# A change to a kernel

A Trainium2 kernel in raw Bass. Each change is traced through the code before it is run; then its result is given, and at the end why.

## The inputs

From the reference program:

~~~python
D_MODEL = 1024
BATCH = 1
SEQ = 256
DEPTH = 2
CTX_LEN = 256
GRID_W = 64
EPS = 1e-6
ROPE_BASE = 10000.0
Q_BLOCK = 128
MLA_HEADS = 4
MLA_Q_RANK = 256
MLA_KV_RANK = 128
MLA_NOPE_DIM = 128
MLA_ROPE_DIM = 64
MLA_V_DIM = 128
GLA_HEADS = 4
GLA_DK = 64
GLA_DV = 128
GLA_GATE_RANK = 16
GLA_TAU = 16.0
GLA_CHUNK = 64
DIFF_HEADS = 8
DIFF_DIM = 64
FFN_DIM = 2816
N_EXPERTS = 8
TOP_K = 2
EXPERT_DIM = 3584
MOE_BLOCK = 128
N_EVEN = (DEPTH + 1) // 2
N_ODD = DEPTH // 2
IN_A_SIZES = (MLA_Q_RANK, MLA_KV_RANK, MLA_ROPE_DIM,
              GLA_HEADS * GLA_DK, GLA_HEADS * GLA_DK, GLA_HEADS * GLA_DV, GLA_HEADS * GLA_DV,
              GLA_GATE_RANK, GLA_GATE_RANK)
IN_A_DIM = sum(IN_A_SIZES)
MIX_A_DIM = MLA_HEADS * MLA_V_DIM + GLA_HEADS * GLA_DV
MIX_C_DIM = DIFF_HEADS * 2 * DIFF_DIM
kernel_name = 'hybrid_mla_gla_diffattn_moe_dit'
~~~

The reference program's inputs, by name, type and shape:

~~~text
x: float32 [1, 256, 1024]
c: float32 [1, 1024]
ctx: float32 [1, 256, 1024]
c_ctx: float32 [1024]
w_mod: float32 [2, 1024, 6144]
b_mod: float32 [2, 6144]
g_pre_mix: float32 [2, 1024]
g_post_mix: float32 [2, 1024]
g_pre_ffn: float32 [2, 1024]
g_post_ffn: float32 [2, 1024]
w_in_a: float32 [1, 1024, 2016]
mla_g_q: float32 [1, 256]
mla_w_uq: float32 [1, 256, 768]
mla_g_kv: float32 [1, 128]
mla_w_ukv: float32 [1, 128, 1024]
gla_w_gate_f: float32 [1, 16, 256]
gla_b_gate_f: float32 [1, 256]
gla_w_gate_b: float32 [1, 16, 256]
gla_b_gate_b: float32 [1, 256]
gla_g_out: float32 [1, 128]
w_out_a: float32 [1, 1024, 1024]
w_qkv_c: float32 [1, 1024, 3072]
diff_lq1: float32 [1, 64]
diff_lk1: float32 [1, 64]
diff_lq2: float32 [1, 64]
diff_lk2: float32 [1, 64]
diff_g_out: float32 [1, 128]
w_out_c: float32 [1, 1024, 1024]
ffn_w_gate: float32 [1, 1024, 2816]
ffn_w_up: float32 [1, 1024, 2816]
ffn_w_down: float32 [1, 2816, 1024]
moe_w_router: float32 [1, 1024, 8]
moe_w_gate: float32 [1, 8, 1024, 3584]
moe_w_up: float32 [1, 8, 1024, 3584]
moe_w_down: float32 [1, 8, 3584, 1024]
~~~

## The kernel

This version passes the check below. Parts that the changes do not touch are left out, as marked.

~~~python
import math
from contextlib import ExitStack
import numpy as np
import concourse.bass as bass
from concourse import mybir
D, T_CTX, T_LAT = 1024, 256, 256
T = T_CTX + T_LAT
KT = D // 128
TT = T // 128
EPS = 1e-6
MLA_H, Q_RANK, KV_RANK, NOPE, ROPE, VD = 4, 256, 128, 128, 64, 128
MLA_SCALE = (NOPE + ROPE) ** -0.5
# ... lines 13 to 16 left out
DIFF_SCALE = DIFF_D ** -0.5
# ... lines 18 to 38 left out
PARAM, PARAM_W = columns(
# ... lines 40 to 45 stand in the diff
        split.append(len(pieces))
        linear(label, src, index, KT, c0, c1, last)
    def linear(label, src, index, rows, c0, c1, last):
        kmax = PIECE // (c1 - c0)
        n = -(-rows // kmax)
        step = -(-rows // n)
        where[label] = []
        for k0 in range(0, rows, step):
# ... lines 54 to 68 stand in the diff
    split_linear("gq", "w_in_a", 0, COLS_A["gq"], COLS_A["gk"], ("gq", 1))
# ... lines 70 to 82 left out
    tiles.extend(("qr", p) for p in range(2))
    tiles.extend(("kn", h) for h in range(4))
# ... lines 85 to 104 stand in the diff
        split_linear(("fu", n), "ffn_w_up", 0, 256 * n, 256 * n + 256, ("u", 2 * n + 1))
        tiles.extend([("g", 2 * n), ("g", 2 * n + 1), ("u", 2 * n), ("u", 2 * n + 1)])
# ... lines 107 to 114 stand in the diff
        tiles.extend([("qk", 2 * n), ("qk", 2 * n + 1)])
    for n in range(4):
        split_linear(("v1", n), "w_qkv_c", 0, 2048 + 256 * n, 2304 + 256 * n, ("v1", 3, n // 2))
# ... lines 118 to 127 stand in the diff
    tiles.extend([("pos", 0), ("pos", 1), "cnt"])
    return pieces, where, {name: i for i, name in enumerate(tiles)}, split
def pipelined(scores, probs, outs, units):
    steps = []
    for u in range(2):
        steps += scores(u)
    for u in range(units):
        if u + 2 < units:
            steps += scores(u + 2)
        if u % 2 == 0 and u:
            steps.append(outs(u // 2 - 1))
# ... lines 139 to 144 stand in the diff
    return pipelined(lambda u: [("s1", u), ("s2", u)], lambda u: ("dT", u), lambda g: ("do", g), DIFF_H * 2)
def expert_order():
    steps, at = [], 0
    for c in range(EC):
        for kind in "gu":
# ... lines 150 to 159 left out
def vector_order():
    after = {}
    for c in range(EC):
        before = piece_of("d", c - 1) + 1 if c else piece_of("u", 0) + 1
        after.setdefault(min(piece_of("u", c) + 3, PER_EXPERT - 1), []).append(("hidden", c))
        after.setdefault(min(before + 2, PER_EXPERT - 1), []).append(("transposed", c))
    steps = []
# ... lines 167 to 172 left out
def build(nc, stream, const_dram, param_dram, x_dram, out_dram):
# ... lines 174 to 178 left out
    with ctx:
        def sb(name, width, dt=f32):
            return ctx.enter_context(nc.sbuf_tensor(name, [128, width], dt))
        A_ = sb("AREA", 15360 + SPLITS * PIECE)
        area_end = nc.sbuf_base
        X_ = sb("X", KT * T)
        H_ = sb("H", KT * T)
# ... lines 186 to 190 left out
        MOD_ = sb("MOD", 2 * 48 * 2)
        COEF_ = sb("COEF", 2 * 4 * 16)
        SC_ = sb("SC", 16)
        SMALL = sb("SMALL", 64)
        STAT = sb("STAT", 96)
        MROW = sb("MROW", 512)
# ... lines 197 to 210 left out
        def view(t, start, *shape):
            n = int(np.prod(shape))
            v = t[:, start:start + n]
            if len(shape) == 2:
                v = v.rearrange("p (a b) -> p a b", b=shape[1])
            if len(shape) == 3:
                v = v.rearrange("p (a b c) -> p a b c", b=shape[1], c=shape[2])
            return v
        X, H = view(X_, 0, KT, T), view(H_, 0, KT, T)
        MOD = view(MOD_, 0, 2 * 48, 2)
        SC = view(SC_, 0, KT, 2)
        COEF = view(COEF_, 0, 8, 8, 2)
        def const(name):
            return C[:, CONST[name][0]:CONST[name][1]]
        def param(name, a=0, b=None):
            s, e = PARAM[name]
            return PR[:, s + a:(e if b is None else s + b)]
        IDENT, ONES, ROT = const("ident"), const("ones"), const("rot")
# ... lines 229 to 231 left out
        m0 = 8192
        CQ, CKV, KR = view(A_, m0, 2, T), A_[:, m0 + 1024:m0 + 1536], A_[:, m0 + 1536:m0 + 2048]
        QN, KN = view(A_, m0 + 2048, 4, T), view(A_, m0 + 4096, 4, T)
        QR, V = view(A_, m0 + 6144, 2, T), view(A_, m0 + 7168, TT, 512)
# ... lines 236 to 242 stand in the diff
        EX, AA = view(A_, m0 + 2048, 2, 2 * T), view(A_, m0 + 4096, 2, 2 * T)
        ATT = view(A_, m0 + 6144, 4, T)
# ... lines 245 to 275 left out
        def sem(name):
            if name not in made:
                made[name] = ctx.enter_context(nc.semaphore(name))
            return made[name]
# ... lines 280 to 282 left out
        def bank(name):
            return PS[:, tile_no[name] % BANKS, :]
        def wait_written(eng, name):
            eng.wait_ge(written, tile_no[name] + 1)
        def wait_drained(eng, name):
            eng.wait_ge(drained[tile_no[name] % BANKS], tile_no[name] // BANKS + 1)
        def drained_by(ins, name):
            ins.then_inc(drained[tile_no[name] % BANKS], 1)
# ... lines 291 to 298 left out
        def weight(label, kt):
            for n, k0, k1, cols in where[label]:
                if k0 <= kt < k1:
                    return slot(n)[:, (kt - k0) * cols:(kt - k0 + 1) * cols]
        def wait_weight(eng, label, kt):
            for n, k0, k1, cols in where[label]:
                if k0 == kt:
                    wait_piece(eng, n)
# ... lines 307 to 345 left out
        def _(pe):
            def claim(name):
                n = tile_no[name]
                if n >= BANKS:
                    pe.wait_ge(drained[n % BANKS], n // BANKS)
                return PS[:, n % BANKS, :]
            def done(ins, name):
                written_so_far[0] += 1
                assert tile_no[name] + 1 == written_so_far[0], name
                ins.then_inc(written, 1)
            written_so_far = [0]
            def mm(out, lhsT, rhs, start, stop):
                return nc.tensor.matmul(out, lhsT, rhs, start=start, stop=stop)
            def linear(name, label, cols, rhs, n, first, rows=KT, ready=None):
                b = claim(name)
                for kt in range(rows):
                    if first:
                        wait_weight(pe, label, kt)
                    if ready is not None:
                        ready(kt)
                    w = weight(label, kt)[:, cols[0]:cols[1]]
                    i = mm(b[0:cols[1] - cols[0], 0:n], w, rhs(kt), kt == 0, kt == rows - 1)
                done(i, name)
# ... lines 369 to 391 left out
            def split_token_major(stage, names, labels):
                bs = [claim(name) for name in names]
                for half, label in enumerate(labels):
                    wait_split(label)
                    for t, name in enumerate(names):
                        for kt in range(KT):
                            i = three(bs[t][:, 256 * half:256 * half + 256],
                                      split_x(stage, kt, 128 * t, 128 * t + 128), split_weight(label, kt, 0, 256),
# ... lines 400 to 423 stand in the diff
                    ready(k)
                    i = mm(b[:, 0:n], ONES, sq(k), k == 0, k == tiles - 1)
                done(i, name)
            def norm_sum(i, sq, n):
                sum_squares(("ss", i), sq, n, KT,
# ... lines 429 to 435 stand in the diff
                    pe.wait_ge(sem("h_ready"), KT * stage + kt + 1)
# ... lines 437 to 470 left out
            for t in range(TT):
                b = claim(("gx", t))
                for d in range(2):
# ... lines 474 to 479 stand in the diff
            for t in range(TT):
                wait_drained(pe, ("v", t))
            pe.wait_ge(sem("mla_roped"), 3)
            for kind, u in mla_steps():
# ... lines 484 to 496 left out
                else:
                    wait_drained(pe, ("pT", 2 * u))
                    wait_drained(pe, ("pT", 2 * u + 1))
# ... lines 500 to 524 left out
                wait_drained(pe, ("gk", m))
# ... lines 526 to 531 stand in the diff
                    for k in range(2):
# ... lines 533 to 535 left out
            for d in range(2):
                for lv in range(6):
                    pe.wait_ge(sem("level_ready"), 6 * d + lv + 1)
# ... lines 539 to 544 stand in the diff
            for d in range(2):
                for p in range(2):
                    for r in range(2):
                        b = claim(("U", d, p, r))
                        for t in range(TT):
                            for hh in range(2):
                                i = mm(b[64 * hh:64 * hh + 64, 128 * t:128 * t + 128],
                                       KHT[64 * r:64 * r + 64, TT * d + t, 128 * p + 64 * hh:128 * p + 64 * hh + 64],
# ... lines 553 to 558 stand in the diff
            for h in range(GLA_H):
# ... lines 560 to 579 left out
            for m in range(8):
                def y_ready(kt):
                    if kt < 4:
                        wait_drained(pe, ("o", 2 * kt + 1))
                    else:
# ... lines 585 to 593 stand in the diff
                    split_linear(1, ("f" + x, n), [((x, 2 * n + j), pair[j]) for j in range(2)], first=(x, n) == ("g", 0))
# ... lines 595 to 602 stand in the diff
                             first=n == QK_ORDER[0])
# ... lines 604 to 614 left out
            for kind, u in diff_steps():
# ... lines 616 to 627 left out
                else:
                    wait_drained(pe, ("dT", 2 * u))
                    wait_drained(pe, ("dT", 2 * u + 1))
                    b = claim(("do", u))
# ... lines 632 to 643 stand in the diff
                b = claim(("lg", t))
# ... lines 645 to 745 left out
        def _(act):
# ... lines 747 to 751 left out
            act.dma_start(C[:], const_dram).then_inc(sem("const_loaded"), 16)
# ... lines 753 to 765 stand in the diff
            def root_of(name, n, w):
                wait_written(act, name)
                root(bank(name)[:, 0:w], n)
            def squares(src, dst, lo, hi, ready=None):
                for j in range(4):
                    if ready is not None:
                        ready(j)
# ... lines 773 to 779 stand in the diff
                        act.wait_ge(sem("x_scaled"), 4 * stage + kt // 2 + 1)
                    for s in streams:
                        h = H[:, kt, 256 * s:256 * s + 256]
                        i = nc.scalar.activation(h, h, ACT.Identity, scale=COEF[:, 4 * layer + which, kt, s:s + 1],
                                                 bias=MOD[:, 48 * layer + 8 * seg + kt, s:s + 1])
# ... lines 785 to 789 left out
            def input_high(stage, kt):
                act.wait_ge(sem("h_ready"), KT * stage + kt + 1)
                nc.scalar.activation(HH[stage][:, kt, :], H[:, kt, :], ACT.Copy).then_inc(sem("h_hi"), 1)
            def split(k):
# ... lines 794 to 796 left out
                nc.scalar.activation(high(k)[:, 0:w], slot(split_pieces[k])[:, 0:w],
                                     ACT.Copy).then_inc(sem("high_made"), 1)
            def copy_out(name, dst, src=None, func=ACT.Copy, **kw):
                wait_written(act, name)
# ... lines 801 to 807 stand in the diff
# ... lines 808 to 816 left out
            drained_by(nc.scalar.activation(KR[64:128, :], bank("kr")[0:64, :], ACT.Copy), "kr")
# ... lines 818 to 839 left out
            def attend(steps):
                for kind, u in steps:
                    if kind == "s":
                        keys = (2 if u % TT < 2 else 4) * 128
                        act.wait_ge(sem("mla_max"), u + 1)
                        if u >= 3:
                            wait_written(act, ("pT", u - 3))
                        drained_by(nc.scalar.activation(PB[:, u % 3, 0:keys], bank(("s", u))[:, 0:keys], ACT.Exp,
                                                        bias=STAT[:, u:u + 1], scale=MLA_SCALE,
                                                        accum_out=STAT[:, 32 + u:33 + u]), ("s", u))
                    elif kind == "pT":
                        n = 2 if u % TT < 2 else 4
                        g, q = u // 2, u % 2
                        if g >= 2:
                            wait_written(act, ("o", g - 2))
                        copy_out(("pT", u), PT[:, g % 2, 0:n, 128 * q:128 * q + 128],
                                 bank(("pT", u))[:, 0:128 * n].rearrange("p (k q) -> p k q", q=128))
                    elif kind in ("s1", "s2"):
                        j = kind == "s2"
                        act.wait_ge(sem("diff_max"), 2 * u + j + 1)
                        if u >= 3:
                            wait_written(act, ("dT", u - 3))
                        drained_by(nc.scalar.activation((E2 if j else E1)[:, u % 3, :], bank((kind, u)), ACT.Exp,
                                                        bias=STAT[:, 16 * j + u:16 * j + u + 1], scale=DIFF_SCALE,
                                                        accum_out=STAT[:, 32 + 16 * j + u:33 + 16 * j + u]), (kind, u))
                    elif kind == "dT":
                        g, q = u // 2, u % 2
                        if g >= 2:
                            wait_written(act, ("do", g - 2))
                        copy_out(("dT", u), PT1[:, g % 2, :, 128 * q:128 * q + 128],
                                 bank(("dT", u)).rearrange("p (k q) -> p k q", q=128))
                    elif kind == "do":
# ... lines 872 to 882 stand in the diff
            for d in range(2):
# ... lines 884 to 889 left out
# ... lines 890 to 901 stand in the diff
# ... lines 902 to 906 left out
# ... lines 907 to 918 stand in the diff
# ... lines 919 to 921 left out
            for n in range(FT // 2):
                for m in (2 * n, 2 * n + 1):
                    wait_written(act, ("g", m))
                    drained_by(nc.scalar.activation(FF[:, m, :], bank(("g", m)), ACT.Silu), ("g", m))
# ... lines 926 to 930 left out
# ... lines 931 to 943 stand in the diff
            split(k0 + 2)
            for i, n in enumerate(QK_ORDER):
# ... lines 946 to 950 left out
# ... lines 951 to 956 stand in the diff
                copy_out(("yc", m), YO1[:, m, :], bank(("yc", m))[:, 0:256])
# ... lines 958 to 963 stand in the diff
# ... lines 964 to 969 left out
            def expert(e, blocks):
                def split(q):
# ... lines 972 to 975 left out
                    nc.scalar.activation(HI[:, q % SPLITS * PIECE:(q % SPLITS + 1) * PIECE], slot(n),
                                         ACT.Copy).then_inc(sem("hi_made"), 1)
# ... lines 978 to 980 left out
                nc.scalar.activation(XH[:, 0:1024 * blocks], banks(0, 2 * blocks), ACT.Copy).then_inc(sem("x_hi"), 1)
                for kind, c in vector_order():
# ... lines 983 to 992 left out
                    elif kind == "transposed":
                        act.wait_ge(sem("hidden_T"), EC * e + c + 1)
                        nc.scalar.activation(by_block(HTH, blocks), PS[:, 2:2 + blocks, :],
                                             ACT.Copy).then_inc(sem("ht_hi"), 1)
                act.wait_ge(sem("piece_used"), PER_EXPERT * e + PER_EXPERT)
                nc.scalar.activation(YS[:, 0:1024 * blocks], banks(4, 2 * blocks), ACT.Copy).then_inc(sem("y_copied"), 1)
# ... lines 999 to 1008 left out
        def _(dve):
            count = {}
            V_ = nc.vector
            def do(ins, name="dve_step"):
                count[name] = count.get(name, 0) + 1
                ins.then_inc(sem(name), 1)
                dve.wait_ge(sem(name), count[name])
# ... lines 1016 to 1036 stand in the diff
                drain(V_.reciprocal(out, bank(name)[:, 0:width]), name)
            def scaled(i, src, lo, hi, stage=None):
                w = hi - lo
                rstd(("ss", i), RST[:, 0:w], D, w)
                for j in range(4):
# ... lines 1042 to 1044 left out
                    V_.tensor_tensor(H[:, 2 * j:2 * j + 2, lo:hi], src[:, 2 * j:2 * j + 2, lo:hi],
                                     RST[:, 0:w].unsqueeze(1).to_broadcast([128, 2, w]),
                                     ALU.mult).then_inc(sem("x_scaled"), 1)
# ... lines 1048 to 1059 left out
            def residual(i, y, layer, which, streams, ready="x_ready"):
                w = 256 * len(streams)
                if i is not None:
                    rstd(("ss", i), RST[:, 0:w], D, w)
# ... lines 1064 to 1070 stand in the diff
                        ins = V_.scalar_tensor_tensor(x, y[:, kt, 256 * n:256 * n + 256],
# ... lines 1072 to 1078 left out
            for a, b, name, f in ((0, 2, "g_q", math.sqrt(Q_RANK)), (2, 3, "g_kv", math.sqrt(KV_RANK)),
                                  (3, 4, "g_gla", math.sqrt(DV)), (4, 5, "g_diff", math.sqrt(2 * DIFF_D) * (1.0 - LAM_INIT))):
                do(V_.tensor_scalar(SMALL[:, a:b], param(name), f, None, ALU.mult))
# ... lines 1082 to 1089 stand in the diff
                split(k)
# ... lines 1091 to 1097 left out
            for d, name in enumerate(("af", "ab")):
                wait_written(dve, name)
                drain(V_.tensor_copy(AF[0:16, d, :], bank(name)[0:16, :]), name)
            for p in range(2):
                wait_written(dve, ("qr", p))
                drain(V_.tensor_copy(QR[:, p, :], bank(("qr", p))), ("qr", p))
            for t in range(TT):
                wait_written(dve, ("v", t))
                drain(V_.tensor_copy(V[:, t, :], bank(("v", t))), ("v", t))
# ... lines 1107 to 1114 left out
            def attend(steps):
                for kind, u in steps:
                    if kind == "s":
                        keys = (2 if u % TT < 2 else 4) * 128
                        wait_written(dve, ("s", u))
                        do(V_.reduce_max(STAT[:, u:u + 1], bank(("s", u))[:, 0:keys], axis=AX.X))
                        do(V_.tensor_scalar(STAT[:, u:u + 1], STAT[:, u:u + 1], -MLA_SCALE, None, ALU.mult), "mla_max")
                    elif kind == "pT":
                        keys = (2 if u % TT < 2 else 4) * 128
                        wait_drained(dve, ("s", u))
                        do(V_.reciprocal(STAT[:, 32 + u:33 + u], STAT[:, 32 + u:33 + u]))
                        do(V_.tensor_scalar(PB[:, u % 3, 0:keys], PB[:, u % 3, 0:keys], STAT[:, 32 + u:33 + u], None,
                                            ALU.mult), "probs")
                    elif kind == "o":
                        wait_written(dve, ("o", u))
                        drain(V_.tensor_copy(H[:, u // 2, 256 * (u % 2):256 * (u % 2) + 256], bank(("o", u))[:, 0:256]),
                              ("o", u))
                    elif kind in ("s1", "s2"):
                        j = kind == "s2"
                        c = 16 * j + u
                        wait_written(dve, (kind, u))
                        do(V_.reduce_max(STAT[:, c:c + 1], bank((kind, u)), axis=AX.X))
                        do(V_.tensor_scalar(STAT[:, c:c + 1], STAT[:, c:c + 1], -DIFF_SCALE, None, ALU.mult), "diff_max")
                    elif kind == "dT":
                        wait_drained(dve, ("s1", u))
                        wait_drained(dve, ("s2", u))
                        do(V_.reciprocal(STAT[:, 32 + u:33 + u], STAT[:, 32 + u:33 + u]))
                        do(V_.reciprocal(STAT[:, 48 + u:49 + u], STAT[:, 48 + u:49 + u]))
                        do(V_.tensor_scalar(E2[:, u % 3, :], E2[:, u % 3, :], STAT[:, 48 + u:49 + u], SMALL[:, 10:11],
                                            ALU.mult, ALU.mult))
                        do(V_.scalar_tensor_tensor(E1[:, u % 3, :], E1[:, u % 3, :], STAT[:, 32 + u:33 + u],
                                                   E2[:, u % 3, :], ALU.mult, ALU.subtract), "diff_probs")
# ... lines 1147 to 1158 stand in the diff
                wait_written(dve, ("att", "diag", h))
                a = ATT[:, h, :].rearrange("p (c t) -> p c t", t=128)
                drained_by(V_.tensor_tensor(a, bank(("att", "diag", h)).rearrange("p (c t) -> p c t", t=128),
                                            const("diag2").unsqueeze(1).to_broadcast([128, TT, 128]), ALU.mult),
                           ("att", "diag", h))
            for h in range(GLA_H):
                wait_drained(dve, ("att", "diag", h))
# ... lines 1166 to 1185 left out
            def decayed(n):
                d, m = n // 6, LEVELS[n % 6]
                qh = 1 - d
                blocks = lambda a: a.rearrange("p (b u m) -> p b u m", u=2, m=m)
                dve.wait_ge(sem("level_exp"), n + 1)
                if n < 2:
                    for t in range(TT):
                        wait_written(dve, ("kT", n, t))
                else:
                    wait_written(dve, ("att", ((n - 2) // 6, (n - 2) % 6), 3))
                V_.tensor_tensor(blocks(AA[:, n % 2, :])[:, :, qh, :], blocks(EX[:, n % 2, :])[:, :, qh, :],
                                 blocks(A_[:, 0:1024])[:, :, qh, :], ALU.mult)
                do(V_.tensor_tensor(blocks(AA[:, n % 2, :])[:, :, 1 - qh, :], blocks(EX[:, n % 2, :])[:, :, 1 - qh, :],
                                    blocks(A_[:, 1024:2048])[:, :, 1 - qh, :], ALU.mult), "level_ready")
            def add_scores(n):
                mask = C[:, CONST["masks"][0] + 128 * n:CONST["masks"][0] + 128 * n + 128].bitcast(u32)
                for h in range(GLA_H):
                    name = ("att", (n // 6, n % 6), h)
                    wait_written(dve, name)
                    drained_by(V_.copy_predicated(ATT[:, h, :].rearrange("p (c t) -> p c t", t=128),
                                                  mask.unsqueeze(1).to_broadcast([128, TT, 128]),
                                                  bank(name).rearrange("p (c t) -> p c t", t=128)), name)
# ... lines 1208 to 1219 stand in the diff
                for p in range(2):
# ... lines 1221 to 1224 left out
                    for j, c in enumerate(left):
# ... lines 1226 to 1230 left out
                        else:
                            k = 64 + 16 * d + 8 * p + c
                            ins = V_.scalar_tensor_tensor(state(d, p, nxt), state(d, p, c), STAT[:, k:k + 1], u,
                                                          ALU.mult, ALU.add)
                        if lasts[c % 2] == c:
# ... lines 1236 to 1241 stand in the diff
            for h in range(GLA_H):
# ... lines 1243 to 1246 left out
                do(V_.tensor_tensor(y, y, GR[:, h, :], ALU.mult), "gla_out")
# ... lines 1248 to 1257 stand in the diff
            split(k0 + 1)
            split(k0 + 2)
            for n in range(FT // 2):
                if 2 * n + 3 < FT:
                    split(k0 + 2 * n + 3)
                for m in (2 * n, 2 * n + 1):
                    wait_written(dve, ("u", m))
                    wait_drained(dve, ("g", m))
# ... lines 1266 to 1276 stand in the diff
                split(k0 + k)
# ... lines 1278 to 1280 left out
            for n in range(2):
                for t in range(TT):
                    wait_written(dve, ("v1", t, n))
                    drained_by(V_.tensor_copy(V1[:, t, 512 * n:512 * n + 512], bank(("v1", t, n))), ("v1", t, n))
                if n == 0:
                    split(k0 + 11)
            for m in range(8):
                wait_written(dve, ("rot", m))
                s2 = const("sin").unsqueeze(1).to_broadcast([128, 2, 256])
                drain(V_.tensor_tensor(TMP[:].rearrange("p (a b) -> p a b", b=256),
                                       bank(("rot", m)).rearrange("p (a b) -> p a b", b=256), s2, ALU.mult), ("rot", m))
# ... lines 1292 to 1303 stand in the diff
            GATE, SPOS, CMP = view(RT, 80, 2, E), view(RT, 96, 2, E + 1), view(RT, 128, 8, 8)
            CMQ = view(RT, 192, 8, 8)
            for t in range(2):
                wait_written(dve, ("lg", t))
                drain(V_.tensor_copy(LG[:, t, :], bank(("lg", t))[:, 0:E]), ("lg", t))
# ... lines 1309 to 1429 left out
def kernel(**inputs):
# ... lines 1431 to 1439 left out
        for kind, c, _ in expert_order():
# ... lines 1441 to 1450 left out
    param = np.zeros((128, PARAM_W), np.float32)
    def put(name, v, rows=128):
# ... lines 1453 to 1468 left out
    args = [nc.dram_tensor(n, v.shape, _mybir.dt.float32, kind="ExternalInput").ap() for n, v in arrays.items()]
    args.append(nc.dram_tensor("out_dram", (D, T_LAT), _mybir.dt.float32, kind="ExternalOutput").ap())
# ... lines 1471 to 1473 left out
~~~

## The check

Each version is built for the chip and then run in the instruction-level simulator with its race detector on. The run must end, and the outputs must be finite and agree with the reference within bounds. A version can fail by a data race, a semaphore race, a deadlock, NaN or inf, wrong values, a read of memory that it has not written, or a refusal by the build. The simulator fills memory that was never written with NaN and refuses most reads of bytes that still belong to an earlier tile. The race detector takes semaphore waits and drains, with what follows from them, as order. Queue order serves between TensorE's matmuls and transposes, except in the row-tile case below; on another engine it does not order a compute instruction's write after an earlier compute instruction's read, whatever the distance. It also counts as data races, when nothing orders them, two engines on one PSUM bank and 32-partition quadrant, reads included; two matmuls from different row tiles of one tiling mode into one bank and quadrant; and two Pool instructions in which different Q7 cores both read or both write the same 16 partitions, the cores being counted from each operand's start partition. A wait on an engine's compute instruction covers its earlier compute instructions. Most reads of SBUF or PSUM bytes last written under another tensor's name are refused, padding included.

## Change 1, to the kernel above

~~~diff
--- before.py
+++ after.py
@@ -40,6 +40,9 @@
     ("c", 16), ("g_pre_mix", 16), ("g_post_mix", 16), ("g_pre_ffn", 16), ("g_post_ffn", 16),
     ("b_mod", 96), ("g_q", 2), ("g_kv", 1), ("g_gla", 1), ("g_diff", 1),
     ("lq1", 64), ("lk1", 64), ("lq2", 64), ("lk2", 64), ("router", 64), ("w_gate", 512), ("b_gate", 512))
+MOD_LEVELS = {1: 8, 3: 9, 5: 10, 7: 11, 9: 12}
+def mod_rows(g):
+    return [x for x in (g - 1, g) if (x == g - 1 and g not in (0, 4)) or (x == g and g in (3, 23))]
 def plan():
     pieces, where, tiles, split = [], {}, [], []
     def split_linear(label, src, index, c0, c1, last):
@@ -54,15 +57,12 @@
             k1 = min(k0 + step, rows)
             where[label].append((len(pieces), k0, k1, c1 - c0))
             pieces.append((src, index, k0, k1, c0, c1, last))
-    def mod(layer, chunks):
-        for n in chunks:
-            linear(("mod", layer, n), "w_mod", layer, KT, 512 * n, 512 * n + 512, ("mod", layer, n))
-            tiles.append(("mod", layer, n))
-            if n:
-                tiles.append(("modT", layer, n - 1))
-        if n == 11:
-            tiles.append(("modT", layer, n))
-    mod(0, range(12))
+    def mod(*chunks):
+        for g in chunks:
+            linear(("mod", g), "w_mod", g // 12, KT, g % 12 * 512, g % 12 * 512 + 512, ("mod", g))
+            tiles.append(("mod", g))
+            tiles.extend(("modT", x) for x in mod_rows(g))
+    mod(0, 1, 2, 3)
     tiles.append(("ss", 0))
     split_linear("cq", "w_in_a", 0, COLS_A["cq"], COLS_A["ckv"], ("cq", 1))
     split_linear("ckv", "w_in_a", 0, COLS_A["ckv"], COLS_A["gq"], "kr")
@@ -85,20 +85,27 @@
     tiles.extend(("v", t) for t in range(TT))
     tiles.extend([("rotq", 0), ("rotq", 1), "rotk"])
     tiles.extend(("gx", t) for t in range(TT))
+    mod(4, 5)
     tiles.extend(x for x in mla_steps())
     tiles.extend(("cum", d, k) for d in range(2) for k in range(2))
     tiles.extend(("att", "diag", h) for h in range(4))
-    tiles.extend(("kT", d, t) for d in range(2) for t in range(TT))
-    tiles.extend(("att", (d, lv), h) for d in range(2) for lv in range(6) for h in range(4))
+    for d in range(2):
+        mod(6 + d)
+        tiles.extend(("kT", d, t) for t in range(TT))
+    for n in range(12):
+        tiles.extend(("att", (n // 6, n % 6), h) for h in range(4))
+        if n in MOD_LEVELS:
+            mod(MOD_LEVELS[n])
     tiles.extend(("U", d, p, r) for d in range(2) for p in range(2) for r in range(2))
+    mod(13, 14)
     tiles.extend(("og", h) for h in range(4))
     tiles.extend(("ssg", h) for h in range(4))
     for n in range(2):
         linear(("out_a", n), "w_out_a", 0, KT, 512 * n, 512 * n + 512, ("ya", 4 * n + 3))
     tiles.extend(("ya", m) for m in range(8))
-    mod(1, range(0, 4))
+    mod(15)
     tiles.append(("ss", 1))
-    mod(1, range(4, 8))
+    mod(16, 17)
     tiles.append(("ss", 2))
     for n in range(FT // 2):
         split_linear(("fg", n), "ffn_w_gate", 0, 256 * n, 256 * n + 256, ("g", 2 * n + 1))
@@ -107,8 +114,9 @@
     for m in range(8):
         linear(("fd", m), "ffn_w_down", 0, FT, 128 * m, 128 * m + 128, ("yf", m))
         tiles.append(("yf", m))
-    mod(1, range(8, 12))
+    mod(18)
     tiles.append(("ss", 3))
+    mod(19, 20)
     tiles.append(("ss", 4))
     for n in QK_ORDER:
         split_linear(("qk", n), "w_qkv_c", 0, 256 * n, 256 * n + 256, ("qk", 2 * n + 1))
@@ -118,10 +126,12 @@
     tiles.extend(("v1", t, n) for n in range(2) for t in range(TT))
     tiles.extend(("rot", m) for m in range(8))
     tiles.extend(x for x in diff_steps())
+    mod(21, 22)
     for n in range(2):
         linear(("out_c", n), "w_out_c", 0, KT, 512 * n, 512 * n + 512, ("yc", 4 * n + 3))
     tiles.extend(("ssd", h) for h in range(8))
     tiles.extend(("yc", m) for m in range(8))
+    mod(23)
     tiles.extend([("ss", 5), ("ss", 6)])
     tiles.extend([("lg", 0), ("lg", 1)])
     tiles.extend(("ht", t, n) for t in range(2) for n in range(2))
@@ -139,6 +149,17 @@
         steps.append(probs(u))
     steps.append(outs(units // 2 - 1))
     return steps
+def vector_steps(steps):
+    late, out = [], []
+    for kind, u in steps:
+        if kind in ("s", "s1", "s2") and u >= 2:
+            late.append((kind, u))
+        else:
+            out.append((kind, u))
+            if kind in ("pT", "dT"):
+                out += late
+                late = []
+    return out
 def mla_steps():
     return pipelined(lambda u: [("s", u)], lambda u: ("pT", u), lambda g: ("o", g), MLA_H * TT)
 def diff_steps():
@@ -236,7 +257,7 @@
         PB = view(A_, m0 + 9216, 3, 512)
         PT = view(A_, m0 + 10752, 2, 4, 256)
         AF = view(A_, m0 + 10752, 2, T)
-        LE = view(A_, m0 + 2048, TT, 512)
+        LE = view(H_, 4 * T, TT, 512)
         SQ0 = view(A_, 0, KT, T)
         SQM = view(A_, 19968, 3, T)
         CUM = view(A_, m0, 4, T)
@@ -400,24 +421,20 @@
                                       kt == 0, kt == KT - 1)
                         if half:
                             done(i, name)
-            def mod(layer, chunks):
-                def rows(n):
-                    wait_drained(pe, ("mod", layer, n))
-                    b = claim(("modT", layer, n))
-                    for j in range(4):
-                        i = nc.tensor.transpose(b[:, 2 * j:2 * j + 2], MROW[0:2, 128 * j:128 * j + 128],
-                                                IDENT[0:2, 0:2])
-                    done(i, ("modT", layer, n))
-                for n in chunks:
-                    b = claim(("mod", layer, n))
+            def mod(*chunks):
+                for g in chunks:
+                    b = claim(("mod", g))
                     for kt in range(KT):
-                        wait_weight(pe, ("mod", layer, n), kt)
-                        i = mm(b[0:2, :], SC[:, kt, :], weight(("mod", layer, n), kt), kt == 0, kt == KT - 1)
-                    done(i, ("mod", layer, n))
-                    if n:
-                        rows(n - 1)
-                if n == 11:
-                    rows(n)
+                        wait_weight(pe, ("mod", g), kt)
+                        i = mm(b[0:2, :], SC[:, kt, :], weight(("mod", g), kt), kt == 0, kt == KT - 1)
+                    done(i, ("mod", g))
+                    for x in mod_rows(g):
+                        wait_drained(pe, ("mod", x))
+                        b = claim(("modT", x))
+                        for j in range(4):
+                            i = nc.tensor.transpose(b[:, 2 * j:2 * j + 2], MROW[0:2, 128 * j:128 * j + 128],
+                                                    IDENT[0:2, 0:2])
+                        done(i, ("modT", x))
             def sum_squares(name, sq, n, tiles, ready):
                 b = claim(name)
                 for k in range(tiles):
@@ -429,7 +446,7 @@
                             lambda k: pe.wait_ge(sem("squares"), 4 * i + k // 2 + 1) if k % 2 == 0 else None)
             pe.wait_ge(sem("silu_c"), 1)
             pe.wait_ge(sem("const_loaded"), 16)
-            mod(0, range(12))
+            mod(0, 1, 2, 3)
             norm_sum(0, lambda k: SQ0[:, k, :], T)
             def h_ready(stage):
                 def ready(kt):
@@ -474,6 +491,7 @@
                     i = mm(b[:, 256 * d:256 * d + 256], AF[0:16, d, 128 * t:128 * t + 128],
                            param("w_gate", 256 * d, 256 * d + 256)[0:16, :], True, True)
                 done(i, ("gx", t))
+            mod(4, 5)
             for h in range(MLA_H):
                 wait_drained(pe, ("kn", h))
                 wait_drained(pe, ("qn", h))
@@ -526,6 +544,7 @@
             for h in range(GLA_H):
                 pairs(("att", "diag", h), gk, gq)
             for d in range(2):
+                mod(6 + d)
                 pe.wait_ge(sem("decayed_keys"), d + 1)
                 for t in range(TT):
                     b = claim(("kT", d, t))
@@ -539,6 +558,8 @@
                     for h in range(GLA_H):
                         a = AA[:, lv % 2, :]
                         pairs(("att", (d, lv), h), a, a)
+                    if 6 * d + lv in MOD_LEVELS:
+                        mod(MOD_LEVELS[6 * d + lv])
             for d in range(2):
                 for t in range(TT):
                     wait_drained(pe, ("kT", d, t))
@@ -553,6 +574,7 @@
                                        GV[64 * r:64 * r + 64, t, 128 * (2 * p + hh):128 * (2 * p + hh) + 128],
                                        True, True)
                         done(i, ("U", d, p, r))
+            mod(13, 14)
             for h in range(GLA_H):
                 wait_drained(pe, ("att", (1, 5), h))
             pe.wait_ge(sem("decayed_queries"), 2)
@@ -585,9 +607,9 @@
                         pe.wait_ge(sem("gla_out"), kt - 3)
                 linear(("ya", m), ("out_a", m // 4), (128 * (m % 4), 128 * (m % 4) + 128), hx, T, m % 4 == 0,
                        ready=y_ready if m == 0 else None)
-            mod(1, range(0, 4))
+            mod(15)
             norm_sum(1, lambda k: SQY[:, k, :], T)
-            mod(1, range(4, 8))
+            mod(16, 17)
             norm_sum(2, lambda k: SQY[:, k, :], T)
             for n in range(FT // 2):
                 for x in "gu":
@@ -595,8 +617,9 @@
             for m in range(8):
                 linear(("yf", m), ("fd", m), (0, 128), lambda k: FF[:, k, :], T, True, rows=FT,
                        ready=(lambda k: wait_drained(pe, ("u", k))) if m == 0 else None)
-            mod(1, range(8, 12))
+            mod(18)
             norm_sum(3, lambda k: SQY[:, k, :], T)
+            mod(19, 20)
             norm_sum(4, lambda k: SQY[:, k, :], T)
             for n in QK_ORDER:
                 split_linear(2, ("qk", n), [(("qk", 2 * n + j), pair[j]) for j in range(2)], 0 if n >= 4 else T_CTX,
@@ -632,12 +655,14 @@
                     for k in range(TT):
                         i = mm(b[:, 0:256], V1[:, k, 128 * u:128 * u + 128], PT1[:, u % 2, k, :], k == 0, k == 3)
                     done(i, ("do", u))
+            mod(21, 22)
             for h in range(DIFF_H):
                 sum_squares(("ssd", h), lambda k: SQD[:, h, :], 256, 1,
                             lambda k: pe.wait_ge(sem("diff_squares"), h + 1))
             for m in range(8):
                 linear(("yc", m), ("out_c", m // 4), (128 * (m % 4), 128 * (m % 4) + 128), hl, 256, m % 4 == 0,
                        ready=(lambda k: pe.wait_ge(sem("diff_out"), k + 1)) if m == 0 else None)
+            mod(23)
             norm_sum(5, lambda k: SQ1[:, k, :], 256)
             norm_sum(6, lambda k: SQ1[:, k, :], 256)
             for t in range(2):
@@ -753,13 +778,12 @@
             act.dma_start(X, x_dram.rearrange("(k p) t -> p k t", p=128)).then_inc(sem("x_loaded"), 16)
             act.wait_ge(sem("param_loaded"), 16)
             nc.scalar.activation(SC_[:], param("c"), ACT.Silu).then_inc(sem("silu_c"), 1)
-            def mod(layer, chunks):
-                for n in chunks:
-                    wait_written(act, ("mod", layer, n))
-                    if n or layer:
-                        wait_written(act, ("modT", layer, n - 1) if n else ("modT", 0, 11))
-                    drained_by(nc.scalar.activation(MROW[0:2, :], bank(("mod", layer, n))[0:2, :], ACT.Copy),
-                               ("mod", layer, n))
+            def mod(*chunks):
+                for g in chunks:
+                    wait_written(act, ("mod", g))
+                    if g:
+                        wait_written(act, ("modT", g - 1))
+                    drained_by(nc.scalar.activation(MROW[0:2, :], bank(("mod", g))[0:2, :], ACT.Copy), ("mod", g))
             def root(out, n):
                 k = 5 + (D, Q_RANK, 2 * DIFF_D).index(n)
                 nc.scalar.activation(out, out, ACT.Sqrt, bias=SMALL[:, k:k + 1]).then_inc(sem("rooted"), 1)
@@ -773,7 +797,7 @@
                     nc.scalar.activation(dst[:, 2 * j:2 * j + 2, :], src[:, 2 * j:2 * j + 2, lo:hi],
                                          ACT.Square).then_inc(sem("squares"), 1)
             def modulate(layer, which, stage, streams):
-                act.wait_ge(sem("coefs"), layer + 1)
+                act.wait_ge(sem("coefs"), {(0, 0): 1, (0, 2): 2, (1, 0): 3, (1, 2): 5}[layer, which])
                 seg = 0 if which == 0 else 3
                 for kt in range(KT):
                     if kt % 2 == 0:
@@ -801,7 +825,7 @@
                 drained_by(nc.scalar.activation(dst, bank(name) if src is None else src, func, **kw), name)
             act.wait_ge(sem("x_loaded"), 16)
             squares(X, SQ0, 0, T)
-            mod(0, range(12))
+            mod(0, 1, 2, 3)
             act.wait_ge(sem("eps_ready"), 3)
             split(0)
             root_of(("ss", 0), D, T)
@@ -872,11 +896,12 @@
                         wait_written(act, ("do", u))
                         nc.scalar.activation(SQD[:, u, :], bank(("do", u))[:, 0:256],
                                              ACT.Square).then_inc(sem("diff_squares"), 1)
-            attend(mla_steps())
             act.wait_ge(sem("gate_abs"), 1)
             act_do("act_gate", LE, LE, ACT.Exp)
             act.wait_ge(sem("gate_plus"), 1)
             act_do("act_gate", LE, LE, ACT.Ln)
+            mod(4, 5)
+            attend(mla_steps())
             for d in range(2):
                 for k in range(2):
                     copy_out(("cum", d, k), CUM[:, 2 * d + k, :])
@@ -890,12 +915,18 @@
                 edge = 63 if d == 0 else 0
                 nc.scalar.activation(STAT[:, 64 + 16 * d:80 + 16 * d].rearrange("p (k c) -> p k c", c=8),
                                      CUM[:, 2 * d:2 * d + 2, edge::CHUNK], ACT.Exp).then_inc(sem("chunk_decay"), 1)
+            mod(6)
             for t in range(2 * TT):
+                if t == TT:
+                    mod(7)
                 name = ("kT", t // TT, t % TT)
                 copy_out(name, KHT[:, t, :], bank(name)[:, 0:256])
             for n in range(12):
                 act.wait_ge(sem("level_exponents"), n + 1)
                 nc.scalar.activation(EX[:, n % 2, :], EX[:, n % 2, :], ACT.Exp).then_inc(sem("level_exp"), 1)
+                if n - 2 in MOD_LEVELS:
+                    mod(MOD_LEVELS[n - 2])
+            mod(13, 14)
             for h in range(GLA_H):
                 wait_written(act, ("og", h))
                 nc.scalar.activation(EX[:, h // 2, T * (h % 2):T * (h % 2) + T], bank(("og", h)),
@@ -907,12 +938,12 @@
             for m in range(8):
                 wait_drained(act, ("ya", m))
             squares(YO, SQY, 0, T)
-            mod(1, range(0, 4))
+            mod(15)
             root_of(("ss", 1), D, T)
             def x_ready(base):
                 return lambda j: act.wait_ge(sem("x_ready"), base + 2 * j + 2)
             squares(X, SQY, 0, T, x_ready(0))
-            mod(1, range(4, 8))
+            mod(16, 17)
             k0 = STAGE_PIECES[1][0]
             split(k0)
             root_of(("ss", 2), D, T)
@@ -931,13 +962,14 @@
             for m in range(8):
                 wait_drained(act, ("yf", m))
             squares(YO, SQY, 0, T)
-            mod(1, range(8, 12))
+            mod(18)
             act.wait_ge(sem("lam_logits"), 1)
             act_do("lam_exp", SMALL[:, 8:10], SMALL[:, 8:10], ACT.Exp)
             root_of(("ss", 3), D, T)
             k0 = STAGE_PIECES[2][0]
             split(k0)
             squares(X, SQY, 0, T, x_ready(8))
+            mod(19, 20)
             root_of(("ss", 4), D, T)
             modulate(1, 0, 2, (0, 1))
             split(k0 + 1)
@@ -951,6 +983,7 @@
                 split(k0 + i + 3)
             split(k0 + 11)
             attend(diff_steps())
+            mod(21, 22)
             for h in range(DIFF_H):
                 root_of(("ssd", h), 2 * DIFF_D, 256)
             for m in range(8):
@@ -958,6 +991,7 @@
             for m in range(8):
                 wait_drained(act, ("yc", m))
             squares(YO1, SQ1, 0, 256)
+            mod(23)
             root_of(("ss", 5), D, 256)
             squares(X, SQ1, T_CTX, T, x_ready(16))
             root_of(("ss", 6), D, 256)
@@ -1016,21 +1050,22 @@
             def drain(ins, name):
                 drained_by(ins, name)
                 wait_drained(dve, name)
-            def mod(layer, chunks):
-                for n in chunks:
-                    wait_written(dve, ("modT", layer, n))
-                    b = bank(("modT", layer, n))[:, 0:8].rearrange("p (m s) -> p m s", s=2)
-                    bias = param("b_mod", 48 * layer + 4 * n, 48 * layer + 4 * n + 4).unsqueeze(2)
-                    drain(V_.tensor_tensor(MOD[:, 48 * layer + 4 * n:48 * layer + 4 * n + 4, :], b,
-                                           bias.to_broadcast([128, 4, 2]), ALU.add), ("modT", layer, n))
-            def coefs(layer):
-                for which, (seg, gain, one) in enumerate(((1, "g_pre_mix", 1.0), (2, "g_post_mix", 0.0),
-                                                          (4, "g_pre_ffn", 1.0), (5, "g_post_ffn", 0.0))):
-                    c = COEF[:, 4 * layer + which, :, :]
+            def mod(*chunks):
+                for g in chunks:
+                    wait_written(dve, ("modT", g))
+                    b = bank(("modT", g))[:, 0:8].rearrange("p (m s) -> p m s", s=2)
+                    bias = param("b_mod", 4 * g, 4 * g + 4).unsqueeze(2)
+                    drain(V_.tensor_tensor(MOD[:, 4 * g:4 * g + 4, :], b, bias.to_broadcast([128, 4, 2]), ALU.add),
+                          ("modT", g))
+            def coefs(layer, *which):
+                for w in which:
+                    seg, gain, one = ((1, "g_pre_mix", 1.0), (2, "g_post_mix", 0.0),
+                                      (4, "g_pre_ffn", 1.0), (5, "g_post_ffn", 0.0))[w]
+                    c = COEF[:, 4 * layer + w, :, :]
                     m = MOD[:, 48 * layer + 8 * seg:48 * layer + 8 * seg + 8, :]
                     g = param(gain, 8 * layer, 8 * layer + 8).unsqueeze(2).to_broadcast([128, 8, 2])
                     do(V_.tensor_scalar(c, m, one, math.sqrt(D), ALU.add, ALU.mult))
-                    do(V_.tensor_tensor(c, c, g, ALU.mult), "dve_step" if which < 3 else "coefs")
+                    do(V_.tensor_tensor(c, c, g, ALU.mult), "coefs" if w == which[-1] else "dve_step")
             def rstd(name, out, n, width):
                 count["rooted"] = count.get("rooted", 0) + 1
                 dve.wait_ge(sem("rooted"), count["rooted"])
@@ -1064,7 +1099,6 @@
                 for j in range(4):
                     do(V_.tensor_tensor(y[:, 2 * j:2 * j + 2, 0:w], y[:, 2 * j:2 * j + 2, 0:w],
                                         RST[:, 0:w].unsqueeze(1).to_broadcast([128, 2, w]), ALU.mult))
-                dve.wait_ge(sem("coefs"), layer + 1)
                 for kt in range(KT):
                     for n, s in enumerate(streams):
                         x = X[:, kt, 256 * s:256 * s + 256]
@@ -1082,8 +1116,8 @@
             for j, (a, b) in enumerate((("lq1", "lk1"), ("lq2", "lk2"))):
                 do(V_.tensor_tensor(TMP[:, 0:64], param(a), param(b), ALU.mult))
                 do(V_.reduce_sum(SMALL[:, 8 + j:9 + j], TMP[:, 0:64], axis=AX.X), ("dve_step", "lam_logits")[j])
-            mod(0, range(12))
-            coefs(0)
+            mod(0, 1, 2, 3)
+            coefs(0, 0)
             split(0)
             scaled(0, X, 0, T, 0)
             for k in range(1, 6):
@@ -1147,12 +1181,13 @@
                     elif kind == "do":
                         dve.wait_ge(sem("diff_squares"), u + 1)
                         drain(V_.tensor_copy(OD[:, u, :], bank(("do", u))[:, 0:256]), ("do", u))
-            attend(mla_steps())
             do(V_.scalar_tensor_tensor(LE, LX, -1.0, LX, ALU.mult, ALU.min), "gate_abs")
             dve.wait_ge(sem("act_gate"), 1)
             do(V_.tensor_scalar(LE, LE, 1.0, None, ALU.add), "gate_plus")
             dve.wait_ge(sem("act_gate"), 2)
             do(V_.scalar_tensor_tensor(LX, LX, 0.0, LE, ALU.min, ALU.subtract), "log_decays")
+            mod(4)
+            attend(vector_steps(mla_steps()))
             def cum_of(d, k):
                 return CUM[:, 2 * d + k, :].rearrange("p (c i) -> p c i", i=CHUNK)
             for h in range(GLA_H):
@@ -1208,12 +1243,19 @@
                 for h in range(GLA_H):
                     wait_drained(dve, ("att", (n // 6, n % 6), h))
             exponents(0)
+            mod(5)
             exponents(1)
+            mod(6)
+            decayed(0)
             for n in range(12):
-                decayed(n)
+                if n + 1 < 12:
+                    decayed(n + 1)
                 if n + 2 < 12:
                     exponents(n + 2)
                 add_scores(n)
+                if n in MOD_LEVELS:
+                    mod(MOD_LEVELS[n] - 1)
+            coefs(0, 1, 2, 3)
             for d in range(2):
                 dve.wait_ge(sem("chunk_decay"), d + 1)
             for d in range(2):
@@ -1236,6 +1278,7 @@
                             drain(ins, name)
                         else:
                             do(ins, "states_step")
+            mod(12, 13)
             for h in range(GLA_H):
                 dve.wait_ge(sem("gla_squares"), h + 1)
                 drain(V_.tensor_copy(AA[:, h // 2, T * (h % 2):T * (h % 2) + T], bank(("og", h))), ("og", h))
@@ -1248,10 +1291,11 @@
             def after_drained(names):
                 for x in names:
                     wait_drained(dve, x)
-            mod(1, range(0, 3))
+            mod(14)
             after_drained([("ya", m) for m in range(8)])
             residual(1, YO, 0, 1, (0, 1))
-            mod(1, range(3, 7))
+            mod(15, 16)
+            coefs(1, 0)
             k0 = STAGE_PIECES[1][0]
             split(k0)
             scaled(2, X, 0, T, 1)
@@ -1266,11 +1310,11 @@
                     drain(V_.tensor_tensor(FF[:, m, :], FF[:, m, :], bank(("u", m)), ALU.mult), ("u", m))
                 if 2 * n + 4 < FT:
                     split(k0 + 2 * n + 4)
-            mod(1, range(7, 12))
-            coefs(1)
+            mod(17)
             after_drained([("yf", m) for m in range(8)])
             residual(3, YO, 0, 3, (0, 1))
             k0 = STAGE_PIECES[2][0]
+            mod(18, 19)
             split(k0)
             scaled(4, X, 0, T, 2)
             for k in range(1, 11):
@@ -1292,12 +1336,16 @@
                 for j, x in enumerate((Q1[:, m, :], K1[:, m, T_CTX:T])):
                     do(V_.tensor_tensor(x, x, const("cos"), ALU.mult))
                     do(V_.tensor_tensor(x, x, TMP[:, 256 * j:256 * j + 256], ALU.add), ("dve_step", "diff_roped")[j])
-            attend(diff_steps())
+            attend(vector_steps(diff_steps()))
+            mod(20, 21)
+            coefs(1, 1)
             for h in range(DIFF_H):
                 rstd(("ssd", h), RST[:, 0:256], 2 * DIFF_D, 256)
                 do(V_.scalar_tensor_tensor(H[:, h, T_CTX:T], OD[:, h, :], SMALL[:, 4:5], RST[:, 0:256], ALU.mult,
                                            ALU.mult), "diff_out")
             after_drained([("yc", m) for m in range(8)])
+            mod(22, 23)
+            coefs(1, 2, 3)
             residual(5, YO1, 1, 1, (1,))
             scaled(6, X, T_CTX, T)
             LG, RK, SEL = view(RT, 0, 2, E), view(RT, 48, 2, E), view(RT, 64, 2, E)
~~~

### Trace

1. Hunks in order.
- `MOD_LEVELS`, `mod_rows`: global chunk numbers g = 0..23, and which `modT` tiles follow each.
- `plan`: modulation pieces and tiles spread through the whole plan.
- `vector_steps`: a new step order for the Vector engine.
- `LE`: moves from AREA at m0+2048 to H_ at 4*T.
- Tensor engine: `mod(*chunks)` and its call sites.
- Scalar engine: `mod`, `modulate` wait values, gate work and `mod(4, 5)` before `attend(mla_steps())`, further `mod` calls.
- Vector engine: `mod`, `coefs(layer, *which)`, the `coefs` wait leaves `residual`, gate work moves ahead of MLA, `decayed` runs one level ahead, both `attend` calls take `vector_steps(...)`.

2. Does `mod_rows` give every chunk once? g=0: none. g=1: [0]. g=3: [2, 3]. g=4: none. g=5: [4]. g=12: [11]. g=23: [22, 23]. All 24 `modT` tiles appear. Plan and Tensor calls agree: 0-3; 4,5; 6,7 inside `d`; 8..12 after levels 1,3,5,7,9; 13,14; 15; 16,17; 18; 19,20; 21,22; 23. The assertion in `done` holds at these places.

3. Can MROW be overwritten early? Scalar `mod` has `wait_written(act, ("modT", g - 1))` for g>0; the Tensor transpose of x has `wait_drained(pe, ("mod", x))`. For g=4, modT 3 was written after chunk 3. For g=6, Tensor writes mod 6, then modT 5 from the drained mod 5, and only then does Scalar copy mod 6. This closes.

4. Are MOD rows ready for the coefficients? `coefs(0, 0)` reads segment 1, columns 8..15, chunks 2 and 3; done. `coefs(0, 1, 2, 3)` reads columns 16..23 and 32..47, chunks 4,5,8..11; Vector runs 4, 5, 6, then 7..11 at levels 1..9. `coefs(1, 0)` reads 56..63, chunks 14,15, after `mod(15, 16)`. `coefs(1, 1)` reads chunks 16,17 after `mod(20, 21)`. `coefs(1, 2, 3)` follows 22,23. The semaphore reaches 1,2,3,4,5, matching waits 1,2,3,5. `residual` reads COEF on the engine that made it, and `do` waits after each step, so the removed wait is covered.

5. Does LE collide in H? MLA outputs go to `H[:, u // 2, ...]`, u=0..7, hence H rows 0..3; LE occupies rows 4..7. Later GLA output comes after `log_decays`. LX's address and its drain stand in left-out lines; nothing printed shows an overlap.

6. Levels. `decayed(1)` needs `level_exp` 2 and kT(1, t); Tensor gets past mod 7 because Scalar drains mod 6 before the kT copies. At n=1, Vector makes exponents(3), adds scores, then waits for modT 7. Tensor has mod 8 followed by modT 7, and Scalar drained mod 7 already. Scalar drains mod 8 after `level_exponents` reaches 4, made in that same trip before the modT wait. At n=9, exponents(11) precedes modT 11, whose source mod 11 Scalar drains on its trip n=9. AA for n+1 waits on `att` of n-1. No cycle here.

7. Stage 2: Scalar calls `split(k0)` before `mod(19, 20)`. Could that starve the weight ring? Tensor can write mod 19, modT 18 (mod 18 is drained) and mod 20 without this Scalar work; only modT 19 waits. The piece for k0 therefore needs no release beyond tiles that get written. Closed.

8. Original step order from `pipelined`: for each u, scores(u+2), then outs(u//2-1) when u is even and nonzero, then probs(u). MLA gives s0,s1,s2,p0,s3,p1,s4,o0,p2,s5,p3. `vector_steps` gives s0,s1,p0,s2,p1,s3,o0,p2,s4,p3,s5. Does MLA run? Scalar s4 waits for `mla_max` 5, from Vector s4, which stands behind o0 and p2. Vector o0 needs only ("o", 0) written. Tensor writes it once pT0 and pT1 are drained, which Scalar does before s4. Vector p2 needs s2 drained, already done. Then s4 proceeds. Counts stay ascending in u. MLA passes.

9. Now the same for diff attention. Scalar and Tensor still use `diff_steps()`: s1_0,s2_0,s1_1,s2_1,s1_2,s2_2,dT0,s1_3,s2_3,dT1,s1_4,s2_4,do0,dT2,...
Vector uses `vector_steps(diff_steps())`: the pairs of u=0,1, then dT0, pair 2, dT1, pair 3, do0, dT2, pair 4. The pair (s1,4),(s2,4) sits in `late` when do0 arrives; `late` is flushed only at "pT"/"dT", so do0 goes out first.
Does Vector do0 depend on Scalar? Yes, unlike MLA's "o": `dve.wait_ge(sem("diff_squares"), u + 1)`, value 1 for u=0. The increment is Scalar's own "do" branch: `nc.scalar.activation(SQD[:, u, :], ...).then_inc(sem("diff_squares"), 1)`.

10. Values at that point. Vector has completed pairs 0..3, so `diff_max` = 8, and stands at `diff_squares` >= 1. Scalar has finished exps for units 0..3 and the dT0 and dT1 copies, and next meets s1_4: `act.wait_ge(sem("diff_max"), 2 * u + j + 1)` = 9. That ninth increment is Vector's s1_4, behind do0 and dT2. Scalar's do0, which would raise `diff_squares` to 1, is behind s1_4 and s2_4. Each engine executes its waits in program order, so neither moves.
Can another increment release either? `squares` is a different semaphore, and the printed increments of `diff_squares` and `diff_max` are only these. Tensor can write do0 once dT0 and dT1 are drained, but this satisfies neither wait. In the old order Vector took pair 4 before do0, so `diff_max` was 10 and Scalar reached its do0.

11. Later places, briefly: `mod(21, 22)` and `mod(23)` have consistent chains but are never reached. The cycle holds on every schedule, depends on no timing or bank number, and comes before any output is written. No certain race or unwritten read was found ahead of it. The forecast is a deadlock in diff attention at unit 4, between the Vector wait on `diff_squares` and the Scalar wait on `diff_max`.

Verdict before the run: it deadlocks (chance of passing: 3 in 100).

### Result

The version deadlocked.

~~~text
DeadlockException: Deadlock detected!
simulate(): machine quiescent with 6 timeline(s) still parked — deadlock:
  Core 0: ACT waits for DVE, DVE waits for ACT.
  The program has branches, so an instruction said to be still to come may never run.
  Core 0: ACT is stuck at I-7667 (EventSemaphore, just before kernel.py:886): diff_max (Sem177) is 8 and must be >= 9. DVE I-9740 (TensorScalarPtr, kernel.py:1171) would add 1, but comes 8 instructions after I-9725, where DVE is stuck; 23 more instructions would add to it.
  Core 0: DVE is stuck at I-9725 (TensorCopy, kernel.py:1183): diff_squares (Sem137) is 0 and must be >= 1. ACT I-7673 (Activation, kernel.py:897) would add 1, but comes 4 instructions after I-7667, where ACT is stuck; 7 more instructions would add to it.
  Core 0: PL is stuck at I-10793 (EventSemaphore): barrier_Pool_Activation_PE_DVE_SP_gather (Sem96) is 0 and must be >= 4. ACT I-10784 (Drain, just after kernel.py:789) would add 1, but comes 395 instructions after I-7667, where ACT is stuck; 3 more instructions would add to it.
  Core 0: PE is stuck at I-4472 (EventSemaphore, just before kernel.py:649): diff_probs (Sem136) is 2 and must be >= 3. DVE I-9735 (TensorScalarPtr, kernel.py:1179) would add 1, but comes 5 instructions after I-9725, where DVE is stuck; 13 more instructions would add to it.
  Core 0: SP is stuck at I-283 (DMACopy, kernel.py:354): tiles_written (Sem115) is 312 and must be >= 356. PE I-4476 (Matmult, kernel.py:649) would add 1, but comes 4 instructions after I-4472, where PE is stuck; 76 more instructions would add to it.
~~~

## Trying a fix

Steps 9 and 10 found this: ACT's unmet `diff_max` 8 of 9 is ("s1", 4), DVE's unmet `diff_squares` 0 of 1 is ("do", 0). `vector_steps` must release deferred scores before each "do"; MLA's "o" has no such wait and keeps its order.

~~~diff
--- before.py
+++ after.py
@@ -156,4 +156,7 @@
             late.append((kind, u))
         else:
+            if kind == "do":
+                out += late
+                late = []
             out.append((kind, u))
             if kind in ("pT", "dT"):
~~~

Pair 4 now precedes ("do", 0), so `diff_max` reaches 10 and the Scalar engine reaches its square. The same holds at every even unit; odd units keep the deferral, since "dT" needs only earlier drained scores. No count, tile or address changes. The remaining risk is a second fault in `mod(21, 22)`, `mod(23)` or the late coefficients, never reached before, though their printed waits look consistent. Chance of passing: 90 in 100.

The patched version passed the check.

The run confirms that the patched version completes with `vector_steps` releasing held scores before "do". The patch cures the fault and gives up the deferral for pairs 4, 6, up to 14. "The same holds at every even unit" is too wide: pair 2 still comes after dT0, and no scores are held at do6. MLA keeps its order. The patched version was not run on a chip.

## Why change 1 failed

The rule comes from the code: each engine meets its own waits in program order, so two engines that signal each other need compatible step orders. What protected these lines before the change was the shared list: both called `attend(diff_steps())`, which puts pair 4 ahead of do0 on each.

A chip would hang too: the waits cannot be met, and the Trainium skill's page on debugging hangs names an unsatisfiable set of semaphore waits as a cause. No chip run is shown.

The trace in hindsight. The forecast was right, and by the real cause. Steps 9 and 10 decided it, and the run bears out their values. Step 8 rightly clears MLA, where Vector's "o" needs only a written tile. Step 5 left LX's place open because its lines are left out, and step 7 argued without the slot count; the run got past both places without a report, and the patched version passes with both unchanged. The trace named no second fault.

To carry over. When one engine's copy of a shared step list is reordered, check for each moved pair of steps whether another engine, directly or through a third, signals one and waits for the other in the opposite order. Do this for every kind of step the list carries, since "o" had no such handshake here and "do" had one.
